# A change to a kernel

A Trainium2 kernel in raw Bass. Each change is traced through the code before it is run; then its result is given, and at the end why.

## The inputs

From the reference program:

~~~python
D_MODEL = 1024
BATCH = 1
SEQ = 2048
DEPTH = 2
DEC_BATCH = 8
DEC_SEQ = 1
PAST_LEN = 4096
PAGE_SIZE = 128
A_WIDTH = D_MODEL // 2
A_GROUPS = 4
A_GROUP_DIM = A_WIDTH // A_GROUPS
CHUNK = 128
B_WIDTH = D_MODEL // 2
B_BLOCKS = 8
B_BLOCK_DIM = B_WIDTH // B_BLOCKS
CONV_W = 4
LRU_C = 8.0
C_HEADS = 16
C_HEAD_DIM = D_MODEL // C_HEADS
C_WIDTH = C_HEADS * C_HEAD_DIM
Q_BLOCK = 128
ATTN_SCALE = C_HEAD_DIM ** -0.5
IN0 = 3 * A_WIDTH + 2 * B_WIDTH
IN1 = 4 * C_WIDTH + C_HEADS
EPS = 1e-6
kernel_name = "hybrid_gmlp_rglru_fox_step"
_drawn_inputs = setup_inputs
def setup_inputs(seed: int = 0) -> dict:
    key = jax.random.key(seed)
    ks = jax.random.split(key, 32)
    n_pages = PAST_LEN // PAGE_SIZE
    used = DEC_BATCH * n_pages
    n_pool = used + max(1, used // 4)
    nrm = lambda k, shape, scale: jax.random.normal(k, shape, jnp.float32) * scale
    page_table = jax.random.permutation(ks[0], n_pool)[:used].reshape(DEC_BATCH, n_pages).astype(jnp.int32)
    a0 = jax.random.uniform(ks[1], (B_WIDTH,), jnp.float32, 0.9, 0.999)
    return {
        "x_prompt": nrm(ks[2], (BATCH, SEQ, D_MODEL), 1.0),
        "x_sample": nrm(ks[3], (DEC_BATCH, DEC_SEQ, D_MODEL), 1.0),
        "state_lru_conv": nrm(ks[4], (DEC_BATCH, CONV_W - 1, B_WIDTH), 1.0),
        "state_lru_h": nrm(ks[5], (DEC_BATCH, B_WIDTH), 0.5),
        "cache_k": nrm(ks[6], (n_pool, PAGE_SIZE, C_HEADS, C_HEAD_DIM), 1.0),
        "cache_v": nrm(ks[7], (n_pool, PAGE_SIZE, C_HEADS, C_HEAD_DIM), 1.0),
        "cache_logf": jax.nn.log_sigmoid(3.0 + nrm(ks[8], (n_pool, PAGE_SIZE, C_HEADS), 1.0)),
        "page_table": page_table,
        "norm0_g": 1.0 + nrm(ks[9], (D_MODEL,), 0.02),
        "w_in0": nrm(ks[10], (D_MODEL, IN0), D_MODEL ** -0.5),
        "gmlp_v_g": 1.0 + nrm(ks[11], (A_GROUPS, A_GROUP_DIM), 0.02),
        "gmlp_w_s": nrm(ks[12], (A_GROUPS, CHUNK, CHUNK), CHUNK ** -0.5),
        "gmlp_b_s": 1.0 + nrm(ks[13], (A_GROUPS, CHUNK), 0.02),
        "lru_conv_w": nrm(ks[14], (CONV_W, B_WIDTH), CONV_W ** -0.5),
        "lru_conv_b": nrm(ks[15], (B_WIDTH,), 0.02),
        "lru_w_r": nrm(ks[16], (B_BLOCKS, B_BLOCK_DIM, B_BLOCK_DIM), B_BLOCK_DIM ** -0.5),
        "lru_b_r": nrm(ks[17], (B_BLOCKS, B_BLOCK_DIM), 0.02),
        "lru_w_i": nrm(ks[18], (B_BLOCKS, B_BLOCK_DIM, B_BLOCK_DIM), B_BLOCK_DIM ** -0.5),
        "lru_b_i": nrm(ks[19], (B_BLOCKS, B_BLOCK_DIM), 0.02),
        "lru_lambda": jnp.log(a0) - jnp.log1p(-a0),
        "w_out0": nrm(ks[20], (A_WIDTH + B_WIDTH, D_MODEL), (A_WIDTH + B_WIDTH) ** -0.5),
        "norm1_g": 1.0 + nrm(ks[21], (D_MODEL,), 0.02),
        "w_in1": nrm(ks[22], (D_MODEL, IN1), D_MODEL ** -0.5),
        "fox_b_f": 3.0 + nrm(ks[23], (C_HEADS,), 0.1),
        "q_norm_g": 1.0 + nrm(ks[24], (C_HEAD_DIM,), 0.02),
        "k_norm_g": 1.0 + nrm(ks[25], (C_HEAD_DIM,), 0.02),
        "w_out1": nrm(ks[26], (C_WIDTH, D_MODEL), C_WIDTH ** -0.5),
    }
def setup_inputs(seed=0):
    import zlib
    import numpy as np
    out = dict(_drawn_inputs(seed))
    spreads = {}
    factors = {'gmlp_v_g': 2.724,
     'gmlp_b_s': 8.0,
     'lru_b_r': 8.0,
     'lru_b_i': 6.424,
     'norm1_g': 2.727,
     'q_norm_g': 8.0,
     'k_norm_g': 2.872}
    for name, (base, spread) in spreads.items():
        noise = np.random.default_rng([zlib.crc32(name.encode()), seed]).standard_normal(out[name].shape)
        drawn = base * np.exp(spread * noise) if base else spread * noise
        out[name] = __import__('jax').numpy.asarray(drawn.astype(out[name].dtype))
    for name, factor in factors.items():
        out[name] = (out[name] * factor).astype(out[name].dtype)
    return out
~~~

## The kernel

This version passes the check below. Parts that the changes do not touch are left out, as marked.

~~~python
import concourse.bass as bass
from concourse import mybir
from contextlib import ExitStack
F32 = mybir.dt.float32
F32R = mybir.dt.float32r
U32 = mybir.dt.uint32
I32 = mybir.dt.int32
ACT = mybir.ActivationFunctionType
ALU = mybir.AluOpType
AX = mybir.AxisListType
ds = bass.ds
P = 128
# ... lines 13 to 15 left out
class Shapes:
    def __init__(s, a):
        _, s.T, s.D = a["x_prompt"].shape
        s.B = a["x_sample"].shape[0]
        s.KB = s.D // P
        s.AW = s.D // 2
        s.G = s.AW // P
        s.H, s.HD = a["cache_k"].shape[2], a["cache_k"].shape[3]
        s.POOL = a["cache_k"].shape[0]
        s.PG = a["page_table"].shape[1]
        s.NT = s.T // P
        s.TS = s.T + s.B
        s.NCH = -(-s.TS // 512)
        s.CW = -(-s.TS // (2 * s.NCH)) * 2
        s.TP = s.NCH * s.CW
        s.NQ = s.NT // 4
        s.PAIRS = s.H // 2
        s.TAPS = a["lru_conv_w"].shape[0]
# ... lines 34 to 40 stand in the diff
        ctx.callback(s.end)
    def end(s):
        if s.used:
# ... lines 44 to 52 left out
    def sems(s, names):
        return [s.sem(n) for n in names.split()]
def wait_apart(eng, sem, value, met, n):
    v = eng.snap(value)
    eng.wait_ge(met, n)
    eng.wait_ge(sem, v)
    eng.nop(nofuse=True)
def each(eng, n, body):
    body(0)
    with eng.Fori(1, n) as i:
        body(i)
# ... lines 64 to 67 left out
def setup(nc, z, a, C):
    with ExitStack() as ctx:
        S = Stage(nc, ctx, "su")
        ws = S.sb("ws", [P, z.G, P])
        st = S.sb("st", [3 * z.B, z.AW])
        sh = S.sb("sh", [z.B, z.AW])
        w00 = S.sb("w00", [z.B, z.G])
        lam = S.sb("lam", [P, z.G])
        t1 = S.sb("t1", [P, z.G])
        ps = S.ps("ps", [P, 3, 512])
        loaded, filled, picked, turned, copied, wmask, lnd, dv = S.sems("loaded filled picked turned copied wmask lnd dv")
# ... lines 79 to 89 left out
        ] + [(w00[b:b + 1, :], a["gmlp_w_s"][:, 0, 0:1].rearrange("g o -> o g")) for b in range(z.B)] \
          + [(C.convw[:, :, k], a["lru_conv_w"][k].rearrange("(g p) -> p g", p=P)) for k in range(z.TAPS)] \
          + [(C.qg[x * z.HD:(x + 1) * z.HD, :], a["q_norm_g"].rearrange("(d o) -> d o", o=1)) for x in range(2)] \
          + [(C.kg[x * z.HD:(x + 1) * z.HD, :], a["k_norm_g"].rearrange("(d o) -> d o", o=1)) for x in range(2)]
# ... lines 94 to 100 left out
        def _(pool):
# ... lines 102 to 107 left out
            for x in range(2):
                pool.wait_ge(picked, 1 + x)
                nc.gpsimd.memset(C.pairsum[x * z.HD:(x + 1) * z.HD, x * z.HD:(x + 1) * z.HD], 1.0).then_inc(picked, 1)
            pool.wait_ge(picked, 3)
            pool.wait_ge(copied, 1)
            nc.gpsimd.affine_select(out=C.wst[:], in_=C.wst[:], compare_op=ALU.is_ge, fill=0.0, base=0,
                                    pattern=[[0, z.G], [1, P]], channel_multiplier=-1).then_inc(wmask, 1)
            pool.wait_ge(wmask, 1)
        @block.tensor
        def _(pe):
            pe.wait_ge(loaded, 16 * len(loads))
            pe.wait_ge(picked, 1)
            for g in range(z.G):
                nc.tensor.transpose(ps[:, 0, g * P:(g + 1) * P], ws[:, g, :], C.ident[:])
            for g in range(z.G):
                nc.tensor.transpose(ps[:, 1, g * 3 * z.B:(g + 1) * 3 * z.B], st[:, g * P:(g + 1) * P],
                                    C.ident[0:3 * z.B, 0:3 * z.B])
            for g in range(z.G):
# ... lines 126 to 137 left out
        def _(dve):
            dve.wait_ge(turned, 1)
            nc.vector.tensor_copy(C.wst[:].rearrange("p g t -> p (g t)"), ps[:, 0, 0:z.G * P]).then_inc(copied, 1)
            nc.vector.tensor_copy(C.stc[:].rearrange("p g r -> p (g r)"), ps[:, 1, 0:z.G * 3 * z.B]).then_inc(dv, 1)
            nc.vector.tensor_copy(C.h0[:].rearrange("p g b -> p (g b)"), ps[:, 2, 0:z.G * z.B]).then_inc(dv, 1)
# ... lines 143 to 147 left out
            nc.vector.tensor_scalar(C.qg[:], C.qg[:], z.HD ** -0.5, None, ALU.mult).then_inc(dv, 1)
            dve.wait_ge(lnd, 3)
            nc.vector.tensor_scalar(C.lsc[:], lam[:], -1.0, 0.0, ALU.mult, ALU.max).then_inc(dv, 1)
            dve.wait_ge(dv, 4 + z.G)
            nc.vector.tensor_tensor(C.lsc[:], C.lsc[:], t1[:], ALU.add).then_inc(dv, 1)
            dve.wait_ge(dv, 5 + z.G)
            nc.vector.tensor_scalar(C.lsc[:], C.lsc[:], -LRU_C, None, ALU.mult).then_inc(dv, 1)
            dve.wait_ge(dv, 6 + z.G)
def tiles_stage(nc, z, C, name, x_of, norm_g=None, xh=None, xl=None, mix=None, w_out=None, x_out=None, lsum=None):
    with ExitStack() as ctx:
        S = Stage(nc, ctx, name)
        proj, norm = mix is not None, norm_g is not None
        xt = S.sb("x", [P, 2, z.D])
        x_in = S.sems("x_in0 x_in1")
        (x1d, sqd, stdd, rcd, xnd, trd, hid, lod, prd, mxd, rbd, rl, padded) = S.sems(
            "x1 squared std rstd xn turned hi lo product mixed spread rl padded")
        w_in, m_in, l_in = S.sem("w_in"), S.sems("m_in0 m_in1"), S.sem("l_in")
        x_st = S.sems("x_st0 x_st1")
        g_in, exd = S.sems("g_in expanded")
# ... lines 167 to 192 left out
        def _(sp):
# ... lines 194 to 216 left out
            else:
# ... lines 218 to 228 left out
                sp.wait_ge(x_st[0], 16 * (z.NT // 2 + 1))
                sp.wait_ge(x_st[1], 16 * (z.NT // 2))
        @block.scalar
        def _(act):
            def hi(n, s, rows, col):
                act.wait_ge(trd, n + 1)
                nc.scalar.activation(xh[:, :, ds(col, rows)], tp[:, s, :, 0:rows], ACT.Copy).then_inc(hid, 1)
# ... lines 236 to 251 left out
        def _(pool):
# ... lines 253 to 256 left out
            if lsum is not None:
                nc.gpsimd.memset(expand[:], 1.0).then_inc(exd, 1)
                pool.wait_ge(exd, 1)
                nc.gpsimd.affine_select(out=expand[:], in_=expand[:], compare_op=ALU.is_ge, fill=0.0, base=0,
                                        pattern=[[1, z.D]], channel_multiplier=-z.HD).then_inc(exd, 1)
                pool.wait_ge(exd, 2)
                nc.gpsimd.affine_select(out=expand[:], in_=expand[:], compare_op=ALU.is_ge, fill=0.0, base=z.HD - 1,
                                        pattern=[[-1, z.D]], channel_multiplier=z.HD).then_inc(exd, 1)
        @block.vector
        def _(dve):
            def lo(n, s, rows, col):
                dve.wait_ge(hid, n + 1)
                nc.vector.tensor_tensor(xl[:, :, ds(col, rows)], tp[:, s, :, 0:rows],
                                        xh[:, :, ds(col, rows)].bitcast(F32), ALU.subtract).then_inc(lod, 1)
# ... lines 271 to 277 left out
            def step(n, s, rows, col, first):
# ... lines 279 to 285 left out
                if norm:
# ... lines 287 to 293 left out
                    if first is not True:
                        lo(n - 1, 1 - s, P, col - P)
# ... lines 296 to 301 left out
            if norm:
                lo(z.NT, 0, z.B, z.T)
        @block.tensor
        def _(pe):
# ... lines 306 to 333 left out
            def step(n, s, rows, col, first):
                if proj:
# ... lines 336 to 342 left out
            if proj:
# ... lines 344 to 347 left out
            if proj and norm:
# ... lines 349 to 355 left out
                with pe.Fori(2, z.NT // 2) if z.NT > 4 else ExitStack() as i:
                    if z.NT > 4:
# ... lines 358 to 361 left out
                product(z.NT, 0, z.B, None)
                turn(z.NT - 1, 1, P, None)
                turn(z.NT, 0, z.B, None)
            else:
                steps(pe, step)
# ... lines 367 to 373 stand in the diff
        S = Stage(nc, ctx, "l0")
        raw = S.sb("raw", [P, z.KB, P])
        wh = S.sb("wh", [P, 2, z.KB, P], F32R)
        wl = S.sb("wl", [P, 2, z.KB, P], F32R)
# ... lines 378 to 380 left out
        ss = S.sb("ss", [P, z.NT + 1, 3])
        wr = S.sb("wr", [P, P])
        wi = S.sb("wi", [P, P])
        keep = S.sb("keep", [P, 2, z.G, z.TAPS - 1 + z.B])
        rows = S.sb("rows", [z.TAPS - 1 + z.B, 2, z.AW])
        pb = [S.ps(f"pb{c}", [P, 512]) for c in range(NCH)]
        px = [S.ps(f"px{c}", [P, 512]) for c in range(3)]
        (raw_in, hi, lo, proj, evac, vturn, vcopy, vsq, vstd, vready, sturn, sread, amix, ast) = S.sems(
            "raw_in hi lo projected evacuated vturned vcopied vsquared vstd vready mixed_s s_read a_mixed a_stored")
        (zeroed, xcready, gate, gated, aexp, th, bpre, bsq, bst, bready, wz, wg_in, conv, dv, kept, kturn, kcopy, kst, vst) = S.sems(
# ... lines 391 to 399 stand in the diff
                    if j == 0:
                        sp.wait_ge(wz, 2)
                        sp.wait_ge(gated, 2 * NCH * g)
                        for x in range(2):
# ... lines 404 to 424 stand in the diff
            pool.dma_start(out["lru_h_prompt"], rows[K - 1:K, 1, :]).then_inc(kst, 16)
            pool.dma_start(out["lru_h_sample"], rows[K:K + z.B, 1, :]).then_inc(kst, 16)
            pool.wait_ge(kst, 16 * 5)
            pool.wait_ge(vst, 16 * z.G)
            pool.wait_ge(ast, 16 * z.G)
# ... lines 430 to 447 stand in the diff
                    if q >= 2:
                        pe.wait_ge(vcopy, QT * g + q - 1)
                    for t in range(4 if q < z.NQ else 1):
                        n = P if q < z.NQ else z.B
# ... lines 452 to 458 stand in the diff
                        pe.wait_ge(sread, QT * g + q - 1)
                    b = px[2 - q % 2]
                    if q < z.NQ:
                        for t in range(4):
                            col = (4 * q + t) * P
                            last = nc.tensor.matmul(b[:, t * P:(t + 1) * P], W[3][:, col:col + P],
                                                    C.wst[:, ds(g, 1), :].rearrange("p o t -> p (o t)"), start=True, stop=True)
                    else:
# ... lines 467 to 474 stand in the diff
                    for x, w in enumerate((wr, wi)):
                        m = 2 * c + x
                        if m >= 2:
# ... lines 478 to 484 stand in the diff
                for g in range(z.G):
                    last = nc.tensor.transpose(px[x][0:z.TAPS - 1 + z.B, g * P:(g + 1) * P], keep[:, x, g, :], C.ident[:])
# ... lines 487 to 509 stand in the diff
                        n = P if q < z.NQ else z.B
                        rowsq = W[3][:, (4 * q + t) * P:(4 * q + t + 1) * P] if q < z.NQ else vs[:]
                        nc.scalar.activation(W[2][0:n, 0:P], rowsq, ACT.Square,
                                             accum_out=ss[0:n, 4 * q + t, 0:1]).then_inc(vsq, 1)
                        act.wait_ge(vsq, (z.NT + 1) * g + 4 * q + t + 1)
                nc.scalar.activation(ss[:, 0:z.NT, 1], ss[:, 0:z.NT, 0], ACT.Sqrt, scale=1.0 / P, bias=C.eps[:]).then_inc(vstd, 1)
# ... lines 516 to 526 stand in the diff
                        wait_apart(act, gate, 2 * NCH * g + m + 1, raw_in, 16)
                        nc.scalar.activation(dst[:, c * CW:(c + 1) * CW], px[m % 2][:, 0:CW], ACT.Sigmoid,
                                             bias=b[:, ds(g, 1)]).then_inc(gated, 1)
                wait_apart(act, gated, 2 * NCH * g + 2 * NCH, raw_in, 16)
                wait_apart(act, kept, 2 * g + 1, raw_in, 16)
                nc.scalar.activation(W[3][:, 0:TP], W[0][:], ACT.Exp, scale=C.lsc[:, ds(g, 1)]).then_inc(aexp, 1)
                wait_apart(act, aexp, g + 1, raw_in, 16)
# ... lines 534 to 558 stand in the diff
                    if q < z.NQ:
                        nc.vector.tensor_copy(W[3][:, 512 * q:512 * q + 512], px[q % 2][:]).then_inc(vcopy, 1)
                    else:
                        nc.vector.tensor_copy(vs[:], px[q % 2][0:z.B, 0:P]).then_inc(vcopy, 1)
                dve.wait_ge(vstd, 2 * g + 2)
                then(g, nc.vector.reciprocal(ss[:, 0:z.NT, 2], ss[:, 0:z.NT, 1]), CH)
                then(g, nc.vector.reciprocal(ss[0:z.B, z.NT, 2:3], ss[0:z.B, z.NT, 1:2]), CH)
                dve.wait_ge(vcopy, QT * g + QT)
                v3 = W[3][:, 0:T].rearrange("p (n d) -> p n d", d=P)
                then(g, nc.vector.tensor_tensor(v3, v3, ss[:, 0:z.NT, 2:3].broadcast_to([P, z.NT, P]), ALU.mult), CH)
                nc.vector.tensor_tensor(v3, v3, C.gv[:].rearrange("p (g d) -> p g d", d=P)[:, gs, :].broadcast_to([P, z.NT, P]),
                                        ALU.mult).then_inc(vready, 1)
                nc.vector.scalar_tensor_tensor(out=vs[:], in0=vs[:], scalar=ss[0:z.B, z.NT, 2:3],
                                               in1=C.gv[0:z.B].rearrange("p (g d) -> p g d", d=P)[:, gs, :].rearrange("p o d -> p (o d)"),
# ... lines 573 to 579 stand in the diff
                    if q < z.NQ:
                        t3 = tmp[:].rearrange("p (n d) -> p n d", d=P)
                        nc.vector.tensor_tensor(t3, px[2 - q % 2][:].rearrange("p (n d) -> p n d", d=P),
# ... lines 583 to 595 left out
                dve.wait_ge(evac, (TILES * g + 4) * NCH)
# ... lines 597 to 603 left out
                for k in range(K):
                    stc = C.stc[:].rearrange("p g (b k) -> p g b k", k=K)[:, gs, :, k:k + 1].rearrange("p o b k -> p (o b k)")
                    ins = nc.vector.scalar_tensor_tensor(out=W[4][:, T:TS], in0=stc, scalar=cw(k), in1=W[4][:, T:TS],
                                                         op0=ALU.mult, op1=ALU.add)
                    if k < K - 1:
                        then(g, ins, CH)
# ... lines 610 to 615 stand in the diff
                then(g, nc.vector.tensor_tensor(W[4][:], W[3][:, 0:TP], W[3][:, 0:TP], ALU.mult), CH)
# ... lines 617 to 622 stand in the diff
                h0 = C.h0[:, gs, :].rearrange("p o b -> p (o b)")
                then(g, nc.vector.tensor_tensor(W[0][:, T:TS], W[3][:, T:TS], h0, ALU.mult), CH)
                then(g, nc.vector.tensor_tensor(W[0][:, T:TS], W[0][:, T:TS], W[4][:, T:TS], ALU.add), CH)
                dve.wait_ge(conv, g + 1)
# ... lines 627 to 633 stand in the diff
def project1(nc, z, a, C, xh, xl, D, out):
    T, TS, TP, CW, NCH, B = z.T, z.TS, z.TP, z.CW, z.NCH, z.B
    QT = z.NQ + 1
    with ExitStack() as ctx:
        S = Stage(nc, ctx, "p1")
        raw = S.sb("raw", [P, z.KB, P])
        wh = S.sb("wh", [P, 2, z.KB, P], F32R)
        wl = S.sb("wl", [P, 2, z.KB, P], F32R)
# ... lines 642 to 649 left out
        (raw_in, hi, lo, proj, evac, ssum, rooted, recd, dv, normed, hidone, lodone, hst, lst, gst, turn, rcopy, sqd, rst0, rst1, srst,
         vturn, vrcopy, fact, fdve, fturn, fcopy, fst, padw) = S.sems(
            "raw_in hi lo projected evacuated sumsq rooted recd dv normed hidone lodone hi_stored lo_stored g_stored turned"
            " rows_copied squared rows_stored0 rows_stored1 srows_stored v_turned v_rows_copied fact fdve fturned fcopied fstored padw")
# ... lines 654 to 658 left out
        def _(sp):
            def weights(p, j):
                wait_apart(sp, lo, 4 * p + j, raw_in, 16)
                sp.dma_start(raw[:], a["w_in1"][:, ds(cols[j] + P * p, P)].rearrange("(k p) n -> p k n", p=P)).then_inc(raw_in, 16)
# ... lines 663 to 678 left out
            sp.dma_start(raw[:], a["w_in1"][:, 0:P].rearrange("(k p) n -> p k n", p=P)).then_inc(raw_in, 16)
            each(sp, z.PAIRS - 1, pair)
            pair(z.PAIRS - 1, True)
            sp.wait_ge(padw, 1)
            sp.dma_start(raw[:, :, 0:z.H], a["w_in1"][:, 4 * z.D:4 * z.D + z.H].rearrange("(k p) n -> p k n", p=P)).then_inc(raw_in, 16)
        @block.gpsimd
        def _(pool):
            def pair(p):
# ... lines 687 to 691 left out
                wait_apart(pool, evac, (4 * p + 4) * NCH, raw_in, 16)
# ... lines 693 to 702 left out
            each(pool, z.PAIRS, pair)
            pool.wait_ge(fdve, 4)
            pool.dma_start(D.nck[:], R[1][0:z.H, 0:T]).then_inc(fst, 16)
            pool.wait_ge(fcopy, 3)
            pool.dma_start(out["logf_prompt"][0].rearrange("(t r) h -> r t h", r=P),
                           rows[:, 0].rearrange("p t n -> p (t n)")[:, 0:z.NT * z.H].rearrange("p (t h) -> p t h", h=z.H)).then_inc(fst, 16)
            pool.dma_start(out["logf_sample"][:, 0, :], srow[:, 0, 0:z.H]).then_inc(fst, 16)
            pool.wait_ge(fst, 48)
            for sm, n in ((hst, 32 * z.PAIRS), (lst, 32 * z.PAIRS), (gst, 16 * z.PAIRS), (srst, 48 * z.PAIRS),
                          (rst0, 16 * z.NQ * z.PAIRS), (rst1, 16 * z.NQ * z.PAIRS)):
                pool.wait_ge(sm, n)
        @block.tensor
        def _(pe):
            def project(p, j, between=lambda c: None):
                s = j % 2
                pe.wait_ge(lo, 4 * p + j + 1)
                for c in range(NCH):
                    pe.wait_ge(evac, 4 * NCH * p if j == 0 else (4 * p + j - 1) * NCH + c + 1)
                    for k in range(z.KB):
                        last = split3(nc, pb[c][:, 0:CW], (wh[:, s, k, :], wl[:, s, k, :]),
                                      (xh[:, k, c * CW:(c + 1) * CW], xl[:, k, c * CW:(c + 1) * CW]), k, z.KB)
                    last.then_inc(proj, 1)
                    between(c)
            def sums(p, x):
# ... lines 727 to 731 left out
                for c in range(NCH):
                    if c >= 3:
                        pe.wait_ge(rooted, 2 * NCH * p + x * NCH + c - 2)
                    nc.tensor.matmul(px[c % 3][:, 0:CW], C.pairsum[:], R[x][:, c * CW:(c + 1) * CW], start=True, stop=True).then_inc(ssum, 1)
# ... lines 736 to 741 left out
            def turns(p, c):
                for y in range(2 * QT * c // NCH, 2 * QT * (c + 1) // NCH):
                    q = y % QT
                    if y == 0:
                        pe.wait_ge(evac, (4 * p + 3) * NCH)
# ... lines 747 to 776 left out
        def _(act):
            def split_hi(p, j):
                act.wait_ge(raw_in, 16 * (4 * p + j + 1))
                if not (j == 0 and isinstance(p, int) and p == 0):
                    act.wait_ge(proj, (4 * p + j - 1) * NCH)
                nc.scalar.activation(wh[:, j % 2], raw[:], ACT.Copy).then_inc(hi, 1)
            def v_rows(p, c):
                for q in range(2 * QT * c // NCH, min(QT, 2 * QT * (c + 1) // NCH)):
# ... lines 785 to 787 left out
                    if q < z.NQ:
                        act.wait_ge(rst[q % 2], 16 * (z.NQ * p + q // 2))
                        nc.scalar.activation(rows[:, q % 2].rearrange("p t n -> p (t n)"), px[q % 2][:], ACT.Copy).then_inc(vrcopy, 1)
                    else:
                        nc.scalar.activation(srow[:, 2], px[q % 2][0:B, 0:P], ACT.Copy).then_inc(vrcopy, 1)
            def evacuate(p, j, dst, func, squares=None, after=lambda c: None):
                for c in range(NCH):
                    cs = slice(c * CW, (c + 1) * CW)
                    act.wait_ge(proj, (4 * p + j) * NCH + c + 1)
# ... lines 797 to 799 left out
                    nc.scalar.activation(dst[:, cs], pb[c][:, 0:CW], func).then_inc(evac, 1)
                    after(c)
            def root(p, x):
                for c in range(NCH):
                    act.wait_ge(ssum, 2 * NCH * p + x * NCH + c + 1)
                    nc.scalar.activation(R[x][:, c * CW:(c + 1) * CW], px[c % 3][:, 0:CW], ACT.Sqrt, scale=1.0 / z.HD,
                                         bias=C.eps[:]).then_inc(rooted, 1)
            def pair(p, last=False):
# ... lines 808 to 819 left out
                nc.scalar.activation(Hh[:].bitcast(F32R), A[:], ACT.Copy).then_inc(hidone, 1)
# ... lines 821 to 831 left out
                nc.scalar.activation(Hh[:].bitcast(F32R), Bk[:], ACT.Copy).then_inc(hidone, 1)
# ... lines 833 to 840 left out
            for c in range(NCH):
                act.wait_ge(proj, 4 * N * NCH + c + 1)
# ... lines 843 to 850 left out
        def _(dve):
            def split_lo(p, j):
                dve.wait_ge(hi, 4 * p + j + 1)
                nc.vector.tensor_tensor(wl[:, j % 2], raw[:], wh[:, j % 2].bitcast(F32), ALU.subtract).then_inc(lo, 1)
            def normalise(p, x, t, g):
# ... lines 856 to 858 left out
                dve.wait_ge(evac, (4 * p + x + 1) * NCH)
                nc.vector.scalar_tensor_tensor(out=t[:], in0=t[:], scalar=g[:], in1=R[x][:], op0=ALU.mult,
                                               op1=ALU.mult).then_inc(normed, 1)
            def low_part(p, x, t):
                dve.wait_ge(hidone, 2 * p + x + 1)
                dve.wait_ge(normed, 2 * p + x + 1)
                nc.vector.tensor_tensor(R[x][:].bitcast(F32R), t[:], Hh[:], ALU.subtract).then_inc(lodone, 1)
# ... lines 866 to 891 left out
            dve.wait_ge(lo, 4 * N)
            nc.vector.memset(raw[:, :, z.H:P], 0.0).then_inc(padw, 1)
# ... lines 894 to 898 left out
            nc.vector.scalar_tensor_tensor(out=A[0:z.H], in0=A[0:z.H], scalar=0.0, in1=Hh[0:z.H], op0=ALU.min,
                                           op1=ALU.subtract).then_inc(fdve, 1)
# ... lines 901 to 908 left out
            nc.vector.tensor_copy(rows[:, 0].rearrange("p t n -> p (t n)")[:, 0:z.NT * z.H], px[0][:, 0:z.NT * z.H]).then_inc(fcopy, 1)
            nc.vector.tensor_scalar(C.nckt[:].rearrange("p t h -> p (t h)"), px[1][:, 0:z.NT * z.H], -1.0, None, ALU.mult).then_inc(fcopy, 1)
            nc.vector.tensor_copy(srow[:, 0, 0:z.H], px[2][0:B, 0:z.H]).then_inc(fcopy, 1)
            dve.wait_ge(fcopy, 3)
def past(nc, z, a, C, out):
    with ExitStack() as ctx:
        S = Stage(nc, ctx, "pa")
# ... lines 916 to 925 left out
        idx_in, l_in, new_in, made, totd, latm, dv, turned, copied, scand = S.sems("idx_in l_in new_in made tot later dv turned copied scanned")
# ... lines 927 to 934 left out
        def _(pool):
            nc.gpsimd.memset(ones[:], 1.0).then_inc(made, 1)
            nc.gpsimd.memset(later[:], 1.0).then_inc(made, 1)
            nc.gpsimd.memset(C.decay[:, :, :, z.PG:z.PX], NEG).then_inc(made, 1)
            pool.wait_ge(made, 3)
            nc.gpsimd.affine_select(out=later[:], in_=later[:], compare_op=ALU.is_gt, fill=0.0, base=0,
                                    pattern=[[-1, z.GP]], channel_multiplier=1).then_inc(made, 1)
            pool.wait_ge(made, 4)
            lv = later[:].rearrange("q (b g) -> q b g", g=z.PG)
            nc.gpsimd.affine_select(out=lv, in_=lv, compare_op=ALU.is_ge, fill=0.0, base=z.PG - 1,
                                    pattern=[[z.PG, z.SB], [0, z.PG]], channel_multiplier=-1).then_inc(made, 1)
# ... lines 946 to 951 left out
        def _(pe):
            pe.wait_ge(made, 5)
# ... lines 954 to 967 left out
        def _(dve):
            dve.wait_ge(made, 1)
# ... lines 970 to 987 left out
            for n in range(NG):
                for h4 in range(0, z.H, 4):
                    dve.wait_ge(turned, m + 1)
                    nc.vector.tensor_copy(C.decay[:, n * z.SB:(n + 1) * z.SB, h4:h4 + 4, 0:z.PG].rearrange("p b h g -> p h b g"),
                                          pt[m % 2][:, 0:4 * z.GP].rearrange("p (h b g) -> p h b g", h=4, g=z.PG)).then_inc(copied, 1)
                    m += 1
            dve.wait_ge(new_in, 16)
            dve.wait_ge(made, 3)
            nc.vector.tensor_scalar(C.decay[0:1, :, :, z.PG:z.PX].rearrange("p b h o -> p (b h o)"), lnew[:], -1.0, None,
                                    ALU.mult).then_inc(copied, 1)
            dve.wait_ge(copied, m + 1)
def attention(nc, z, a, C, D, out):
    T, TS, B, H, HD, PG, PX = z.T, z.TS, z.B, z.H, z.HD, z.PG, z.PX
    NC = T // 512
    HR = HD + 1
    NS = 2 * sum(4 * (c + 1) for c in range(NC))
    NLD = 10
    VG = PG // 4
    KX = (PG // 2 + 1, PG // 2)
    VI = PG // 4 + 1
    with ExitStack() as ctx:
        S = Stage(nc, ctx, "at")
# ... lines 1010 to 1014 left out
        V = [S.sb(f"v_{s}", [P, z.NT, HR]) for s in range(2)]
        SG = [S.sb(f"sg_{s}", [HD, T]) for s in range(2)]
# ... lines 1017 to 1023 left out
        pt = S.sb("pt", [1, B * PG], I32)
# ... lines 1025 to 1041 left out
        MX = [S.ps(f"mx{x}", [P, 512]) for x in range(2)]
        ST = [S.ps(f"st{x}", [P, 512]) for x in range(2)]
        O = S.ps("o", [P, 512])
        MR = S.ps("mr", [1, 512])
        CV = S.ps("cv", [P, 2, 512])
        (mdone, mread, mnd, mrd, rowd, qk, ex, pv, oed, oea, onesd, pt_in, knew_in, vnew_in, qb_in, kred, sdd,
         smaxd, sall, ssub, sexp, ssum, sl4, slmm, srcp, vdone, vmask, vatt, vcopy, made, masked, sgs_in, fin, fst, sl1, rlw, dvm, sdiag, sspread, smhd) = S.sems(
            "max_product max_read max_neg max_turned max_row scores weights summed left_dve left_act ones_set table_in knew_in vnew_in"
            " qb_in k_reduced decayed smax sall ssub sexp ssum sl4 slsum srcp vpages vmasked vatt vcopied made masked sgs_in final fstored sl1 rl_bounded masks_rounded sdiag sspread smhd")
        ld = S.sems("head_in0 head_in1")
        ogst = S.sems("out_stored0 out_stored1")
        kmul = S.sems("k_times_q_pool k_times_q_dve")
        k_in = S.sems("k_in0 k_in1 k_in2 k_in3")
        v_in = S.sems("v_in0 v_in1")
        def segments(u):
# ... lines 1057 to 1063 left out
        tail = [("SM",), ("SA",), ("SB",), ("SC",), ("SS",), ("SE",), ("SL",), ("SX",), ("SR",)] \
            + [("VG", r) for r in range(VG)] + [("VN",), ("VM",), ("VA",), ("VC",)]
        def schedule(keys, values, last):
# ... lines 1067 to 1108 left out
            assert n == NS and done == len(todo)
            return seq
        block = ctx.enter_context(nc.Block())
        def head_load(eng, h, s, x):
            hs = ds(HD * h, HD)
            dst, src = ((Q2[s][0:HD], D.qh[hs, :]), (KM[s][0:HD], D.kh[hs, :]), (KM[s][HD:HR], D.nck[ds(h, 1), :]),
                        (K1[s][0:HD], D.kh[hs, :]), (K1[s][HD:P], D.kh[hs, :]), (Q1[s][0:HD], D.qh[hs, :]),
                        (Q1[s][HD:P], D.ql[hs, :]), (K2[s][0:HD], D.kl[hs, :]), (SG[s][:], D.sg[hs, 0:T]),
                        (V[s][:, :, 0:HD], out["v_prompt"][0, :, ds(h, 1), :].rearrange("(t r) o d -> r t (o d)", r=P)))[x]
            eng.dma_start(dst.bitcast(F32), src).then_inc(ld[s], 16)
        def times_query(eng, ops, i, g):
            if g < PG:
                eng.wait_ge(k_in[g % 4], 16 * (VG * i + g // 4 + 1))
            else:
                eng.wait_ge(knew_in, 16 * (i + 1))
            if g < 2:
                eng.wait_ge(qb_in, 16 * (i + 1))
            ops.tensor_tensor(kp[:, g % 4], kp[:, g % 4], qb[:], ALU.mult).then_inc(kmul[g % 2], 1)
        def iterations(eng, body):
            body(0, head_start, True)
            body(0, schedule(True, False, False), True)
            if B > 2:
                with eng.Fori(1, B - 1) as i:
# ... lines 1132 to 1134 left out
        def _(sp):
# ... lines 1136 to 1138 left out
            def query(b):
                sp.dma_start(qb[:], D.qs[ds(b, 1), :].rearrange("o d -> (o d)").partition_broadcast(P)).then_inc(qb_in, 16)
            def run(i, seq, first, last):
                for w in seq:
# ... lines 1143 to 1152 left out
                    elif w[0] == "KR":
# ... lines 1154 to 1159 left out
                        elif g < PG:
                            page(kp[:, g % 4], a["cache_k"], PG * i + g + 4).then_inc(k_in[g % 4], 16)
                        else:
                            page(kp[:, 0], a["cache_k"], PG * i + PG).then_inc(k_in[0], 16)
# ... lines 1164 to 1168 left out
            def value_group(b, r):
                for g in range(4):
                    page(vp[:, r % 2, g], a["cache_v"], PG * b + 4 * r + g).then_inc(v_in[r % 2], 16)
            def values(b, r, end):
                if end and r > VG - 2:
                    return
                wait_apart(sp, vdone, VI * b + r + 1, pt_in, 16)
# ... lines 1176 to 1198 left out
            sp.dma_start(sgs[:], D.sg[:, T:TS].rearrange("(k p) b -> p k b", p=P)).then_inc(sgs_in, 16)
            sp.wait_ge(fin, 2)
            sp.dma_start(D.att[:, T:TS].rearrange("(k p) b -> p k b", p=P), atts[:]).then_inc(fst, 16)
            sp.dma_start(D.lsum[:, T:TS], ones[:]).then_inc(fst, 16)
            sp.wait_ge(fst, 32)
        @block.gpsimd
        def _(pool):
            nc.gpsimd.memset(sw[:], 0.0).then_inc(made, 1)
            for s in range(2):
                nc.gpsimd.memset(V[s][:, :, HD:HR], 1.0).then_inc(made, 1)
            nc.gpsimd.memset(ones[:], 1.0).then_inc(made, 1)
            nc.gpsimd.memset(onesh[:], 1.0).then_inc(made, 1)
            nc.gpsimd.memset(headmask[:], 1.0).then_inc(masked, 1)
            nc.gpsimd.memset(maskf[:], 0.0).then_inc(masked, 1)
            pool.wait_ge(masked, 2)
            nc.gpsimd.affine_select(out=maskf[:], in_=maskf[:], compare_op=ALU.is_ge, fill=NEG, base=0,
                                    pattern=[[-1, P]], channel_multiplier=1).then_inc(masked, 1)
            for base, mult, off in ((0, 1, 0), (HD - 1, -1, 0)):
                for x in range(4):
                    pool.wait_ge(masked, (3 if mult == 1 else 7) + x)
                    hm = headmask[32 * x:32 * x + 32, :]
                    nc.gpsimd.affine_select(out=hm, in_=hm, compare_op=ALU.is_ge, fill=0.0, base=base,
                                            pattern=[[mult, z.D]], channel_multiplier=-mult * HD).then_inc(masked, 1)
            pool.wait_ge(masked, 11)
            for s in range(2):
                nc.gpsimd.memset(K2[s][HD:HR].bitcast(F32), 1.0).then_inc(made, 1)
                nc.gpsimd.memset(Q2[s][HD:HR].bitcast(F32), 1.0).then_inc(onesd, 1)
            pool.wait_ge(made, 7)
            pool.wait_ge(onesd, 2)
            def run(i, seq, first):
                pages = 0
                for w in seq:
# ... lines 1231 to 1233 left out
                    elif w[0] == "OE":
                        u = w[1]
                        h, c, s = 2 * i + u // NC, u % NC, u % 2
                        wait_apart(pool, oed, 2 * NC * i + u + 1, made, 7)
                        pool.dma_start(D.att[ds(HD * h, HD), 512 * c:512 * c + 512], og[s][0:HD]).then_inc(ogst[s], 16)
                        wait_apart(pool, oea, 2 * NC * i + u + 1, made, 7)
                        pool.dma_start(D.lsum[ds(h, 1), 512 * c:512 * c + 512], og[s][HD:HR]).then_inc(ogst[s], 16)
                    elif w[0] == "LD" and w[2] == 0:
                        s = w[1]
                        if not (first and s == 0):
                            wait_apart(pool, kmul[0], KX[0] * i + pages, made, 7)
                            wait_apart(pool, pv, NS * i + s * (NS // 2), made, 7)
                            nc.gpsimd.memset(Q2[1 - s][HD:HR].bitcast(F32), 1.0).then_inc(onesd, 1)
# ... lines 1247 to 1252 left out
        def _(pe):
            def run(i, seq, first):
                for w in seq:
# ... lines 1256 to 1303 left out
                    elif w[0] == "SA":
                        pe.wait_ge(smaxd, i)
                        nc.tensor.transpose(CV[0:H, 0, 0:P], smx[:], C.ident[:]).then_inc(sall, 1)
                    elif w[0] == "SC":
                        pe.wait_ge(sdiag, i)
                        nc.tensor.matmul(CV[:, 1, 0:H], onesh[:], smd[:], start=True, stop=True).then_inc(sspread, 1)
                    elif w[0] == "SX":
                        pe.wait_ge(sl4, i)
                        nc.tensor.matmul(CV[:, 0, 0:1], l4[:].rearrange("p l r -> p (l r)"), C.onescol[:], start=True, stop=True).then_inc(slmm, 1)
                    elif w[0] in ("VG", "VN"):
                        r = w[1] if w[0] == "VG" else PG // 4
                        if r == 0:
                            pe.wait_ge(sexp, i)
                            pe.wait_ge(srcp, i)
# ... lines 1318 to 1327 left out
                        last.then_inc(vdone, 1)
                    elif w[0] == "VA":
                        pe.wait_ge(vmask, i)
                        for k in range(z.KB):
                            last = nc.tensor.matmul(CV[:, 0, k:k + 1], cm[:, k * P:(k + 1) * P], C.onescol[:], start=True, stop=True)
                        last.then_inc(vatt, 1)
            pe.wait_ge(made, 7)
            pe.wait_ge(dvm, 2)
# ... lines 1336 to 1338 left out
        def _(act):
            def run(i, seq, first):
                for w in seq:
                    if w[0] == "QK":
# ... lines 1343 to 1345 left out
                        wait_apart(act, qk, NS * i + n + 1, made, 1)
                        nc.scalar.activation(W[n % 3][:, 0:wd], ST[n % 2][:, 0:wd], ACT.Exp,
                                             bias=C.nckt[:, kb, ds(2 * i + u // NC, 1)]).then_inc(ex, 1)
                    elif w[0] == "MR":
# ... lines 1350 to 1352 left out
                        nc.scalar.activation(Q2[s][HD:HR, 512 * c:512 * c + 512], MR[0:1, :], ACT.Copy).then_inc(rowd, 1)
                    elif w[0] == "OE":
# ... lines 1355 to 1357 left out
                        nc.scalar.activation(og[u % 2][HD:HR, :], O[HD:HR, :], ACT.Copy).then_inc(oea, 1)
                    elif w[0] == "LD" and w[2] >= NLD - 2:
                        _, s, x = w
                        if not (first and s == 0):
                            wait_apart(act, oed, 2 * NC * i + s * NC, made, 1)
# ... lines 1363 to 1461 left out
        S = Stage(nc, common, "c")
# ... lines 1463 to 1493 left out
def kernel(**inputs):
# ... lines 1495 to 1504 left out
    (_, T, D), B = inputs["x_prompt"].shape, inputs["x_sample"].shape[0]
    K, W = inputs["state_lru_conv"].shape[1:]
    H, HD = inputs["cache_k"].shape[2:]
# ... lines 1508 to 1517 left out
~~~

## The check

Each version is built for the chip and then run in the instruction-level simulator with its race detector on. The run must end, and the outputs must be finite and agree with the reference within bounds. A version can fail by a data race, a semaphore race, a deadlock, NaN or inf, wrong values, a read of memory that it has not written, or a refusal by the build. The simulator fills memory that was never written with NaN and refuses most reads of bytes that still belong to an earlier tile.

## Change 1, to the kernel above

~~~diff
--- before.py
+++ after.py
@@ -34,7 +34,7 @@
         s.SB = min(s.B * s.PG, P) // s.PG
         s.GP = s.SB * s.PG
         s.PX = s.PG + 1
-        assert s.NT % 8 == 0 and s.B == s.PAIRS and s.NT % 4 == 0 and s.PG % 8 == 0 and s.HD * 2 == P and s.B % s.SB == 0
+        assert s.NT % 16 == 0 and s.AW % (2 * P) == 0 and s.B == s.PAIRS and s.NT % 4 == 0 and s.PG % 8 == 0 and s.HD * 2 == P and s.B % s.SB == 0
 class Stage:
     def __init__(s, nc, ctx, name):
         s.nc, s.ctx, s.name, s.used = nc, ctx, name, []
@@ -367,7 +367,6 @@
 def layer0(nc, z, a, C, xh, xl, mixed, out):
     TILES = 5
     cols = [z.AW, 0, 2 * z.AW, 3 * z.AW, 4 * z.AW]
-    wslot = [j % 2 for j in range(TILES)]
     T, TS, TP, CW, NCH = z.T, z.TS, z.TP, z.CW, z.NCH
     WW = TP + z.TAPS - 1
     with ExitStack() as ctx:
@@ -391,9 +390,15 @@
             "zeroed xc_ready gate_product gated a_exp tanh b_pre b_sqrt b_stored b_ready wz wg_in conv dv kept kturned kcopied kstored vs_stored")
         QT = z.NQ + 1
         block = ctx.enter_context(nc.Block())
+        def chunks(eng, chunk):
+            chunk(0, 0)
+            with eng.Fori(0, (z.G - 2) // 2) as i:
+                chunk(2 * i + 1, 1)
+                chunk(2 * i + 2, 0)
+            chunk(z.G - 1, 1, True)
         @block.sync
         def _(sp):
-            def chunk(g):
+            def chunk(g, par, last=False):
                 for j in range(TILES):
                     wait_apart(sp, lo, TILES * g + j, wz, 2)
                     sp.dma_start(raw[:], a["w_in0"][:, ds(cols[j] + P * g, P)].rearrange("(k p) n -> p k n", p=P)).then_inc(raw_in, 16)
@@ -404,21 +409,21 @@
                             d = slice(64 * x, 64 * x + 64)
                             sp.dma_start(wr[d, d], a["lru_w_r"][ds(2 * g + x, 1)].rearrange("o i j -> (o i) j")).then_inc(wg_in, 16)
                             sp.dma_start(wi[d, d], a["lru_w_i"][ds(2 * g + x, 1)].rearrange("o i j -> (o i) j")).then_inc(wg_in, 16)
-            each(sp, z.G, chunk)
+            chunks(sp, chunk)
         @block.gpsimd
         def _(pool):
             nc.gpsimd.memset(wr[:], 0.0).then_inc(wz, 1)
             nc.gpsimd.memset(wi[:], 0.0).then_inc(wz, 1)
             K = z.TAPS - 1
             pool.dma_start(out["lru_conv_sample"][:, 0:K - 1, :], a["state_lru_conv"][:, 1:K, :]).then_inc(kst, 16)
-            def chunk(g):
+            def chunk(g, par, last=False):
                 wait_apart(pool, vready, 2 * g + 2, wz, 2)
                 pool.dma_start(out["gmlp_v_sample"][:, 0, ds(P * g, P)], vs[:]).then_inc(vst, 16)
                 wait_apart(pool, amix, QT * g + QT, wz, 2)
                 pool.dma_start(mixed[ds(P * g, P), 0:TS], W[1][:, 0:TS]).then_inc(ast, 16)
                 wait_apart(pool, bready, g + 1, wz, 2)
                 pool.dma_start(mixed[ds(z.AW + P * g, P), 0:TS], W[1][:, 0:TS]).then_inc(bst, 16)
-            each(pool, z.G, chunk)
+            chunks(pool, chunk)
             pool.wait_ge(kcopy, 2)
             pool.dma_start(out["lru_conv_prompt"][0], rows[0:K, 0, :]).then_inc(kst, 16)
             pool.dma_start(out["lru_conv_sample"][:, K - 1, :], rows[K:K + z.B, 0, :]).then_inc(kst, 16)
@@ -430,18 +435,19 @@
             pool.wait_ge(bst, 16 * z.G)
         @block.tensor
         def _(pe):
-            def project(g, j):
-                s = wslot[j]
+            def project(g, j, par):
+                s = (par + j) % 2
                 pe.wait_ge(lo, TILES * g + j + 1)
                 for c in range(NCH):
-                    pe.wait_ge(evac, TILES * NCH * g if j == 0 else (TILES * g + j - 1) * NCH + c + 1)
+                    if not (par == 0 and j == 0 and isinstance(g, int)):
+                        pe.wait_ge(evac, (TILES * g + j - 1) * NCH + c + 1)
                     for k in range(z.KB):
                         last = split3(nc, pb[c][:, 0:CW], (wh[:, s, k, :], wl[:, s, k, :]),
                                       (xh[:, k, c * CW:(c + 1) * CW], xl[:, k, c * CW:(c + 1) * CW]), k, z.KB)
                     last.then_inc(proj, 1)
-            def chunk(g):
-                project(g, 0)
-                project(g, 1)
+            def chunk(g, par, last=False):
+                project(g, 0, par)
+                project(g, 1, par)
                 pe.wait_ge(evac, (TILES * g + 1) * NCH)
                 pe.wait_ge(gated, 2 * NCH * g)
                 for q in range(QT):
@@ -452,7 +458,7 @@
                         col = (4 * q + t) * P
                         last = nc.tensor.transpose(px[q % 2][0:n, t * P:(t + 1) * P], W[0][:, col:col + n], C.ident[:])
                     last.then_inc(vturn, 1)
-                project(g, 2)
+                project(g, 2, par)
                 pe.wait_ge(vready, 2 * g + 2)
                 for q in range(QT):
                     if q >= 2:
@@ -467,8 +473,8 @@
                         last = nc.tensor.matmul(b[:, 0:z.B], vs[:], C.w00[:, ds(g, 1), :].rearrange("p o t -> p (o t)"),
                                                 start=True, stop=True)
                     last.then_inc(sturn, 1)
-                project(g, 3)
-                project(g, 4)
+                project(g, 3, par)
+                project(g, 4, par)
                 pe.wait_ge(xcready, g + 1)
                 pe.wait_ge(wg_in, 64 * g + 64)
                 for c in range(NCH):
@@ -478,7 +484,7 @@
                             pe.wait_ge(gated, 2 * NCH * g + m - 1)
                         nc.tensor.matmul(px[m % 2][:, 0:CW], w[:], W[4][:, c * CW:(c + 1) * CW],
                                          start=True, stop=True).then_inc(gate, 1)
-            each(pe, z.G, chunk)
+            chunks(pe, chunk)
             pe.wait_ge(kept, 2 * z.G)
             pe.wait_ge(gated, 2 * NCH * z.G)
             for x in range(2):
@@ -487,23 +493,22 @@
                 last.then_inc(kturn, 1)
         @block.scalar
         def _(act):
-            def split_hi(g, j):
+            def split_hi(g, j, par):
                 act.wait_ge(raw_in, 16 * (TILES * g + j + 1))
-                act.wait_ge(proj, TILES * NCH * g if j < 2 else (TILES * g + j - 1) * NCH)
-                nc.scalar.activation(wh[:, wslot[j]], raw[:], ACT.Copy).then_inc(hi, 1)
+                if not (isinstance(g, int) and g == 0 and j < 2):
+                    act.wait_ge(proj, (TILES * g + j - 1) * NCH)
+                nc.scalar.activation(wh[:, (par + j) % 2], raw[:], ACT.Copy).then_inc(hi, 1)
             def evacuate(g, j, dst, func, off=0):
                 for c in range(NCH):
                     act.wait_ge(proj, (TILES * g + j) * NCH + c + 1)
                     nc.scalar.activation(dst[:, off + c * CW:off + (c + 1) * CW], pb[c][:, 0:CW], func).then_inc(evac, 1)
-            def chunk(g):
-                split_hi(g, 0)
-                split_hi(g, 1)
+            def chunk(g, par, last=False):
                 act.wait_ge(bready, g)
                 evacuate(g, 0, W[0], ACT.Gelu_apprx_tanh)
-                split_hi(g, 2)
+                split_hi(g, 2, par)
                 act.wait_ge(bst, 16 * g)
                 evacuate(g, 1, W[1], ACT.Gelu_apprx_tanh)
-                split_hi(g, 3)
+                split_hi(g, 3, par)
                 for q in range(QT):
                     act.wait_ge(vcopy, QT * g + q + 1)
                     for t in range(4 if q < z.NQ else 1):
@@ -516,11 +521,15 @@
                 nc.scalar.activation(ss[0:z.B, z.NT, 1:2], ss[0:z.B, z.NT, 0:1], ACT.Sqrt, scale=1.0 / P,
                                      bias=C.eps[0:z.B]).then_inc(vstd, 1)
                 evacuate(g, 2, W[2], ACT.Silu)
-                split_hi(g, 4)
+                split_hi(g, 4, par)
                 act.wait_ge(zeroed, g + 1)
                 evacuate(g, 3, W[3], ACT.Copy, z.TAPS - 1)
+                if not last:
+                    split_hi(g + 1, 0, 1 - par)
                 act.wait_ge(ast, 16 * g + 16)
                 evacuate(g, 4, W[1], ACT.Silu)
+                if not last:
+                    split_hi(g + 1, 1, 1 - par)
                 for c in range(NCH):
                     for x, (dst, b) in enumerate(((W[0], C.br), (W[2], C.bi))):
                         m = 2 * c + x
@@ -534,25 +543,26 @@
                 nc.scalar.activation(W[0][:], W[0][:], ACT.Tanh, scale=C.lsc[:, ds(g, 1)]).then_inc(th, 1)
                 act.wait_ge(bpre, g + 1)
                 nc.scalar.activation(W[4][:], W[4][:], ACT.Sqrt, scale=-1.0).then_inc(bsq, 1)
-            each(act, z.G, chunk)
+            split_hi(0, 0, 0)
+            split_hi(0, 1, 0)
+            chunks(act, chunk)
         @block.vector
         def _(dve):
-            def split_lo(g, j):
+            def split_lo(g, j, par):
+                w = (par + j) % 2
                 dve.wait_ge(hi, TILES * g + j + 1)
-                nc.vector.tensor_tensor(wl[:, wslot[j]], raw[:], wh[:, wslot[j]].bitcast(F32), ALU.subtract).then_inc(lo, 1)
+                nc.vector.tensor_tensor(wl[:, w], raw[:], wh[:, w].bitcast(F32), ALU.subtract).then_inc(lo, 1)
             chain = [0]
             def then(g, ins, total):
                 chain[0] += 1
                 ins.then_inc(dv, 1)
                 dve.wait_ge(dv, total * g + chain[0])
             CH = 16
-            def chunk(g):
+            def chunk(g, par, last=False):
                 gs = ds(g, 1)
                 chain[0] = 0
-                split_lo(g, 0)
-                split_lo(g, 1)
-                split_lo(g, 2)
-                split_lo(g, 3)
+                split_lo(g, 2, par)
+                split_lo(g, 3, par)
                 dve.wait_ge(vst, 16 * g)
                 for q in range(QT):
                     dve.wait_ge(vturn, QT * g + q + 1)
@@ -573,7 +583,7 @@
                                                op0=ALU.mult, op1=ALU.mult).then_inc(vready, 1)
                 dve.wait_ge(evac, (TILES * g + 3) * NCH)
                 then(g, nc.vector.tensor_tensor(W[1][:], W[1][:], W[2][:], ALU.mult), CH)
-                split_lo(g, 4)
+                split_lo(g, 4, par)
                 bsv = C.bs[:].rearrange("p (g d) -> p g d", d=P)
                 for q in range(QT):
                     dve.wait_ge(sturn, QT * g + q + 1)
@@ -610,6 +620,8 @@
                     else:
                         ins.then_inc(xcready, 1)
                 nc.vector.tensor_copy(keep[:, 0, gs, :].rearrange("p o n -> p (o n)"), W[3][:, T:T + K + z.B]).then_inc(kept, 1)
+                if not last:
+                    split_lo(g + 1, 0, 1 - par)
                 dve.wait_ge(gated, 2 * NCH * g + 2 * NCH)
                 then(g, nc.vector.tensor_tensor(W[2][:], W[2][:], W[4][:], ALU.mult), CH)
                 dve.wait_ge(aexp, g + 1)
@@ -617,6 +629,8 @@
                 dve.wait_ge(th, g + 1)
                 nc.vector.scalar_tensor_tensor(out=W[4][:], in0=W[4][:], scalar=1.0, in1=W[0][:], op0=ALU.add,
                                                op1=ALU.mult).then_inc(bpre, 1)
+                if not last:
+                    split_lo(g + 1, 1, 1 - par)
                 dve.wait_ge(bsq, g + 1)
                 then(g, nc.vector.tensor_tensor(W[4][:], W[4][:], W[2][:], ALU.mult), CH)
                 nc.vector.tensor_tensor_scan(W[0][:, 0:T], W[3][:, 0:T], W[4][:, 0:T], 0.0, ALU.mult, ALU.add).then_inc(conv, 1)
@@ -627,7 +641,9 @@
                 nc.vector.tensor_copy(keep[:, 1, gs, :].rearrange("p o n -> p (o n)"), W[0][:, T - K:T + z.B]).then_inc(kept, 1)
                 nc.vector.tensor_tensor(W[1][:, 0:TS], W[1][:, 0:TS], W[0][:, 0:TS], ALU.mult).then_inc(bready, 1)
                 assert chain[0] == CH, chain[0]
-            each(dve, z.G, chunk)
+            split_lo(0, 0, 0)
+            split_lo(0, 1, 0)
+            chunks(dve, chunk)
             for x in range(2):
                 dve.wait_ge(kturn, x + 1)
                 nc.vector.tensor_copy(rows[:, x, :], px[x][0:z.TAPS - 1 + z.B, 0:z.AW]).then_inc(kcopy, 1)
~~~

### Trace

1. The diff, in order.
 - Shapes: the assert becomes `s.NT % 16 == 0 and s.AW % (2 * P) == 0`.
 - layer0: `wslot` is removed; `chunks` replaces `each`, with a parity `par` and a flag `last`.
 - sync and gpsimd: only the driver and the signature of `chunk` change (`raw`, `wr`, `wi`, semaphores `raw_in`, `wg_in`).
 - tensor: slot `(par + j) % 2` of `wh`/`wl`; the wait on `evac` for j == 0 becomes per bank of `pb`.
 - scalar: `split_hi` gets a new slot and a new wait on `proj`; tiles 0 and 1 of the next chunk move into the current chunk, tile 0 after `evacuate(g, 3...)` and tile 1 after `evacuate(g, 4...)`.
 - vector: `split_lo` likewise, tile 0 after the first `keep` copy, tile 1 after the `bpre` instruction.

2. Numbers. D = 1024 gives AW = 512 and G = 4. T = 2048 gives NT = 16, TS = 2056, NCH = 5, CW = 412, TP = 2060, NQ = 4, QT = 5. The assert holds: 16 % 16 = 0 and 512 % 256 = 0.

3. `chunks` with G = 4: `chunk(0, 0)`; then `Fori(0, 1)` with one trip, i = 0, giving `chunk(1, 1)` and `chunk(2, 0)`; then `chunk(3, 1, True)`. All four chunks come once, and par equals g % 2 each time. Closed by the loop bounds.

4. Do the slots agree among the engines? The running tile index is t = 5g + j. With par = g % 2, `(par + j) % 2` equals t % 2. For the moved calls, `split_hi(g + 1, 0, 1 - par)` has parity 1 - par, which is that of g + 1. For g = 0: tiles 0 to 4 use slots 0,1,0,1,0; tile 5 uses (1 + 0) % 2 = 1; tile 6 uses slot 0. The tensor queue uses the same formula for every tile.

5. Is a slot of `wh` overwritten while matmuls still read it? Tile t replaces tile t - 2. The wait is `act.wait_ge(proj, (TILES * g + j - 1) * NCH)`, that is (t - 1) * 5, which tiles 0 to t - 2 produce in full. Tile 5 waits for 20, met after tile 3. Tile 6 waits for 25, after tile 4. Tiles 0 and 1 skip the wait and have no predecessor. `wl` is written after `hi` reaches t + 1, behind the same wait. This closes.

6. Is a bank of `pb` overwritten before its evacuation? At g = 1, j = 0 the wait is (5 - 1) * 5 + c + 1 = 21 + c, the evacuation of bank c by tile 4. At g = 3, j = 0, par is 1, so the skip condition is false and the wait is 71 + c. Tile 0 of chunk 0 skips. The weaker wait is exact per bank, and the bank remains held until its own copy has completed.

7. Where does the data for the moved `split_hi` calls come from? The scalar queue in chunk 0, near its end, runs in this order:
 - `evacuate(0, 3, ...)`;
 - `split_hi(1, 0, 1)`, which waits `raw_in` >= 16 * 6 = 96;
 - `act.wait_ge(ast, 16)` and `evacuate(0, 4, W[1], ...)`;
 - `split_hi(1, 1, 1)`, which waits `raw_in` >= 16 * 7 = 112;
 - then the loop `for c in range(NCH)` whose Sigmoid carries `.then_inc(gated, 1)`, ten increments.

8. First moved wait, 96. The sync queue issues load t after `wait_apart(sp, lo, TILES * g + j, wz, 2)`; load 5 needs `lo` >= 5. The fifth `lo` is `split_lo(0, 4, 0)`, after `dve.wait_ge(evac, 15)` and one multiply. `hi` for tile 4 precedes `evacuate(0, 3)` on the scalar queue. So load 5 is issued and `raw_in` reaches 96, provided the sync queue has cleared chunk 0: its gate there is `sp.wait_ge(gated, 2 * NCH * g)` = 0, already met, and loads 1 to 4 follow `lo` = 1 to 4. This wait is satisfied.

9. Does `ast` reach 16 in chunk 0? The gpsimd queue stores W[1] after `amix` reaches 5. The increments of `amix` stand in left-out lines of the vector queue's per-q loop, after `split_lo(0, 4, 0)`. The added scalar wait at 96 depends only on that split, and nothing printed ties `amix` to later scalar work. Then `evacuate(0, 4)` needs `proj` 25; tile 4's projection waits on `lo` >= 5 and the evacuations of tile 3, both done.

10. Second moved wait, 112. Is load 6 issued by then? In the sync queue's `chunk(1, 1)`, j = 0 issues load 5, and then, inside the same trip, the unchanged lines run: `if j == 0:`, `sp.wait_ge(wz, 2)`, `sp.wait_ge(gated, 2 * NCH * g)` = 10, and only then the loads of `wr` and `wi`. j = 1, load 6, stands behind this wait on the same queue. `gated` is incremented in the printed code only by the Sigmoid instructions of the scalar queue. At this point `gated` is 0, since those ten instructions of chunk 0 follow `split_hi(1, 1, 1)`.

11. So the scalar queue waits for `raw_in` = 112, while it stands at 96. The sync queue holds load 6 until `gated` = 10, and the scalar queue alone can raise it, after its present wait. Can another load increment `raw_in`? The loads of `wr` and `wi` increment `wg_in`, and they also stand behind the wait. Could the scalar engine start a Sigmoid ahead of the wait? The Trainium skill states that the scalar queue is strict FIFO, and that a DMA's semaphore wait is made on the issuing sequencer before dispatch. The cycle has no exit.

12. Was it open before the change? The old order put `split_hi(g, 1)` at the head of chunk g, after the ten Sigmoid instructions of chunk g - 1, so `gated` was 10 by then. The move across the gate loop makes the cycle.

13. Other engines at that moment. The tensor queue can finish tile 4 and issue gate products 0 and 1, then waits at `gated` >= 1. The vector queue issues `split_lo(1, 0, 1)` once `hi` is 6, which succeeds, then stops at `dve.wait_ge(gated, 10)`. gpsimd waits for `bready` = 1. None of them raises `gated` or `raw_in`.

14. Vector chain count: the moved splits increment `lo`, not `dv`, so the 16 `then` calls per chunk remain. The order of `lo` increments is still the tile order.

15. Weighing: slots, banks and counts of the new waits hold up in the first chunk, and no unordered access was found ahead of the stall. The cycle between `raw_in` 112 and `gated` 10 comes in chunk 0, on every schedule, before any later chunk. The forecast is a hang.

Verdict before the run: it deadlocks (chance of passing: 3 in 100).

### Result

The version deadlocked.

~~~text
DeadlockException: Deadlock detected!
simulate(): machine quiescent with 38 timeline(s) still parked — deadlock:
  Core 0: ACT waits for SP, SP waits for ACT.
  The program has branches, so an instruction said to be still to come may never run.
  Core 0: ACT is stuck at I-3535 (EventSemaphore, just before kernel.py:500): l0_raw_in (Sem100) is 96 and must be >= 112. SP I-494 (DMACopy, kernel.py:404) adds 16 on each pass of its loo
~~~

## Trying a fix

Steps 10 and 11 found it: `l0_raw_in` at 96, needed 112, is `split_hi(1, 1, 1)` missing load 6, the kernel.py:404 copy held behind `gated` >= 10. The repair must issue tile 1's load before that wait, keeping the wait ahead of the `wr` and `wi` loads.

~~~diff
--- before.py
+++ after.py
@@ -403,5 +403,5 @@
                     wait_apart(sp, lo, TILES * g + j, wz, 2)
                     sp.dma_start(raw[:], a["w_in0"][:, ds(cols[j] + P * g, P)].rearrange("(k p) n -> p k n", p=P)).then_inc(raw_in, 16)
-                    if j == 0:
+                    if j == 1:
                         sp.wait_ge(wz, 2)
                         sp.wait_ge(gated, 2 * NCH * g)
~~~

Load 6 now needs only `lo` >= 6, which `split_lo(1, 0, 1)` supplies before the vector queue waits on `gated`. Load 7 stays behind `gated` >= 10, but its reader `split_hi(1, 2, 1)` follows the Sigmoids. The gate weights keep their guard and the count 64 * g + 64, and no matmul of an earlier chunk can still read them. The remaining risk is a later fault that the hang hid, in left-out lines or the looped pair of chunks. Chance of passing: 88 in 100.

The patched version passed the check.

The run confirms that the cycle is gone and that no second fault lay behind it in the simulator; the patched version was not run on a chip. The patch cures the fault. It gives up nothing of the change: load 7 needs `lo` >= 7, and `split_lo(1, 1, 1)` follows the vector queue's own wait for `gated` >= 10. By the printed waits, the gate block could also follow a later tile's load.

## Why change 1 failed

The rule comes from the code: a queue must not wait for something whose producer waits for a later instruction of that queue. Before the change, the `split_hi` calls for tiles 0 and 1 of each chunk after the first stood behind the previous chunk's ten Sigmoid instructions, and that order protected the gate at `if j == 0:`.

A chip would hang too: the waits are in the program, and the Trainium skill calls the scalar queue strict FIFO (not run).

The trace in hindsight. The forecast of a hang was right. Step 10 decided it, by finding load 6 behind the `gated` wait on the sync queue. Step 11 closed the cycle from the printed sources of `gated`.

Step 9 leaned on left-out lines for `amix`. The message settles that doubt, because ACT got past the `ast` wait and `evacuate(0, 4)` to reach the wait it was stuck at. The slot and bank findings of steps 4 to 6 lie mostly beyond the stall; the patched version keeps those lines and passed, which supports them.

To carry over. When a prefetch for the next loop trip moves ahead of an engine's signalling instructions, follow the prefetched load back through its issuing queue: any wait queued before that load must not need the signals that the move has put behind it.
